# A change to a kernel

A Trainium2 kernel in raw Bass. Each change is traced through the code before it is run; then its result is given, and at the end why.

## The inputs

From the reference program:

~~~python
D_MODEL = 1024
BATCH = 1
SEQ = 256
DEPTH = 1
N_HEADS_A = 8
HEAD_DIM = 64
WIDTH_A = N_HEADS_A * HEAD_DIM
IDX_HEADS = 8
IDX_DIM = 64
TOPK_MAX = 256
N_HEADS_B = 8
WIDTH_B = N_HEADS_B * HEAD_DIM
N_BUCKETS = 32
MAX_DISTANCE = 128
PEER_HEADS = 8
N_KEYS = 128
N_EXPERTS = N_KEYS * N_KEYS
PEER_QDIM = 256
PEER_HALF = PEER_QDIM // 2
PEER_TOPK = 16
Q_BLOCK = 128
TOK_CHUNK = 128
EPS = 1e-6
IN_SPLIT_SIZES = (WIDTH_A, WIDTH_A, WIDTH_A,
                  IDX_HEADS * IDX_DIM, IDX_DIM, IDX_HEADS,
                  WIDTH_B, WIDTH_B, WIDTH_B,
                  D_MODEL, D_MODEL)
IN_WIDTH = 3 * WIDTH_A + IDX_HEADS * IDX_DIM + IDX_DIM + IDX_HEADS + 3 * WIDTH_B + 2 * D_MODEL
MEM_LEN = 256
CONV_CH = D_MODEL // 4
MOBA_WIDTH = D_MODEL // 2
N_MOBA_HEADS = MOBA_WIDTH // HEAD_DIM
GLA_WIDTH = D_MODEL // 4
N_GLA_HEADS = 4
GLA_DV = GLA_WIDTH // N_GLA_HEADS
GLA_DK = GLA_DV // 2
GLA_KEY_WIDTH = N_GLA_HEADS * GLA_DK
GLA_GATE_RANK = 16
GLA_CHUNK = 64
def setup_inputs(seed=0):
    out = dict(first_inputs(seed))
    for name, value in second_inputs(seed + 1).items():
        if name != "x":
            out[name + "_2"] = value
    return out
def setup_inputs(seed=0):
    import zlib
    import numpy as np
    out = dict(_drawn_inputs(seed))
    spreads = {}
    factors = {'b_ada': 3.869,
     'norm1_g': 3.13,
     'norm2_g': 2.907,
     'sc_conv_b_2': 6.102,
     'gla_b_gate_2': 8.0,
     'gla_norm_g_2': 4.015,
     'norm_xattn_g_2': 8.0,
     'norm_mem_g_2': 7.302,
     'ffn_conv_b_2': 23.552,
     'norm_ffn_g_2': 8.0}
    for name, (base, spread) in spreads.items():
        noise = np.random.default_rng([zlib.crc32(name.encode()), seed]).standard_normal(out[name].shape)
        drawn = base * np.exp(spread * noise) if base else spread * noise
        out[name] = __import__('jax').numpy.asarray(drawn.astype(out[name].dtype))
    for name, factor in factors.items():
        out[name] = (out[name] * factor).astype(out[name].dtype)
    return out
~~~

## The kernel

This version passes the check below. Parts that the changes do not touch are left out, as marked.

~~~python
import math
from contextlib import ExitStack
import numpy as np
import concourse.bass as bass
from concourse import mybir
from concourse.alu_op_type import AluOpType as ALU
ACT = mybir.ActivationFunctionType
F32 = mybir.dt.float32
U32 = mybir.dt.uint32
F32R = mybir.dt.float32r
BF16 = mybir.dt.bfloat16
AX = mybir.AxisListType.X
T = 256
# ... lines 14 to 41 left out
    def step(self, n=3):
# ... lines 43 to 52 left out
class Plan:
# ... lines 54 to 57 left out
    def add(self, name, n, where, kind="split"):
        for _ in range(n):
# ... lines 60 to 62 left out
            self.units.append((name, j, where, kind))
    def slots(self, sets):
        n = len(self.units)
        turn, last, uses = {}, {}, {}
        self.slot, self.use, self.slot_prev = [0] * n, [0] * n, [None] * n
        for i, (_, _, where, _) in enumerate(self.units):
            s = sets[where][turn.get(where, 0) % len(sets[where])]
            turn[where] = turn.get(where, 0) + 1
# ... lines 71 to 73 left out
    def buffers(self, ring_of, lead_of, late, free):
# ... lines 75 to 77 left out
        last, at, hi, raw = {}, {}, 0, 0
        order, newest, before = {}, None, ()
        for i, (_, _, _, kind) in enumerate(self.units):
# ... lines 81 to 87 left out
            if ring not in order:
                known = sorted((x for x in ring if x in before and x != newest), key=last.get)
                new = [x for x in ring if x not in before]
                order[ring] = ([x for x in new if x in free] + known + [x for x in ring if x == newest]
# ... lines 92 to 95 left out
            b = newest = order[ring][k % len(ring)]
# ... lines 97 to 120 left out
    def products(self, stages):
# ... lines 122 to 127 left out
        for s in stages:
            if s[0] == "lin":
                _, name, ncols, kt = s
                left = 0
                for p in range(ncols // 2):
                    for j in range(2):
                        for k in range(kt):
# ... lines 135 to 137 left out
                            end = j == 1 and k == kt - 1
# ... lines 139 to 248 left out
    return 2 * ((TB0 + g) // 2)
def rows_on_act(g):
    return g % 3 != 0
def rows_before(g):
    return g - (g + 2) // 3
def evac_counts():
    out, n = {}, {"A": 0, "V": 0}
    for name, blocks, eng, ins in EVAC:
        for p in range(blocks):
            n[eng] += ins
            out[name, p] = (eng, n[eng])
            if name == "u" and gated_before(p):
                n["V"] += 1
                out["gated", p] = ("V", n["V"])
    return out
def build(nc, A, out, scratch, x_kept):
    with ExitStack() as ctx:
        V, S, G, TE, SP = nc.vector, nc.scalar, nc.gpsimd, nc.tensor, nc.sync
        P = stream_plan()
        U = P.units
        EV = evac_counts()
        bank_of, att_bank = block_banks(), attention_banks()
        def sb(name, shape, dt=F32, where=ctx):
            return where.enter_context(nc.sbuf_tensor(name, shape, dt))
        def sem(name):
            return ctx.enter_context(nc.semaphore(name))
        ringb = sb("ringb", [128, 4, UNIT])
        split = sb("split", [128, 3, 2, UNIT], F32R)
        xT = sb("xT", [128, 8, T])
        H = sb("H", [128, 2, 8, T], F32R)
        cst = sb("cst", [128, 768])
        vecs = sb("vecs", [128, A["vecs"].shape[1]])
        mod = sb("mod", [128, 48])
        sm = sb("sm", [128, 160])
        cond = sb("cond", [128, 8])
        rT = sb("rT", [128, 5, T])
        banks = [ctx.enter_context(nc.psum_tensor(f"bank{i}", [128, 512], F32)) for i in range(8)]
        with ExitStack() as ph:
            far = sb("far", [128, 3, UNIT], where=ph)
            PA = sb("PA", [128, 20672], where=ph)
            Yb = sb("Yb", [128, 2, 4, T], F32R, where=ph)
            Ya = sb("Ya", [128, 2, 4, T], F32R, where=ph)
            zbuf = sb("zbuf", [128, 2, 3, 384], where=ph)
            split1 = sb("split1", [128, 1, 2, UNIT], F32R, where=ph)
            ada_acc = sb("ada_acc", [128, 2, UNIT], where=ph)
        with ExitStack() as ph:
            PR = sb("PR", [128, 128 * 256], where=ph)
            cpw = sb("cpw", [128, 640], where=ph)
            rt = sb("rt", [128, 3, 256], where=ph)
        far2 = sb("far2", [128, 6, UNIT])
        with ExitStack() as ph:
            Ym = sb("Ym", [128, 2, 8, T], F32R, where=ph)
            MH = sb("MH", [128, 2, 8, T], F32R, where=ph)
            PB = sb("PB", [128, 16384], where=ph)
            sc_g = sb("sc_g", [128, 1024], where=ph)
            split5 = sb("split5", [128, 2, UNIT], F32R, where=ph)
        with ExitStack() as ph:
            act_t = sb("act_t", [128, 2, 22, T], F32R, where=ph)
            split4 = sb("split4", [128, 4, 2, UNIT], F32R, where=ph)
            ftmp = sb("ftmp", [128, 4, 768], where=ph)
        def pieces(t, *sizes):
            at, got = 0, []
            for n in sizes:
                got.append(t[:, at:at + n])
                at += n
            assert at <= t.shape[1], at
            return got
        ident, ones, tri_gt = cst[:, 0:128], cst[:, 128:256], cst[:, 256:384]
        up_strict, bd64, iota = cst[:, 384:512], cst[:, 512:640], cst[:, 640:768]
        up2 = up_strict.rearrange("p (o i) -> p o i", o=1).broadcast_to((128, 2, 128))
        qiT, kiT, qaT, kaT, va, qbT, kbT, vb, sg, bm, madd, relw, sc_a = pieces(
            PA, 1024, 256, 1024, 1024, 1024, 1024, 1024, 1024, 4096, 3072, 384, 2304, 3072)
        qi3, qa3, ka3, va3, qb3, kb3, vb3 = (tri3(qiT, 4), tri3(qaT, 4), tri3(kaT, 4), tri3(va, 2), tri3(qbT, 4), tri3(kbT, 4), tri3(vb, 2))
        sg3, bm3 = tri3(sg, 16), tri3(bm, 8)
        relb, wk = relw[:, 0:2048], relw[:, 2048:2304]
        xs3 = tri3(relb, 8)
        ohs = sc_a[0:32, :]
        zs = [flat(zbuf[:, i, :, :]) for i in range(2)] + [relw[:, 0:1152], relw[:, 1152:2304]]
        zs = [[z[:, i * 384:(i + 1) * 384] for i in range(3)] for z in zs]
        def diagonals(z):
            return tri3(z, 3)[:, 0:3:2, :]
        P3 = PR[:, :].rearrange("p (i t) -> p i t", t=T)
        o96 = 96 * 256
        SC = PR[:, o96:o96 + 4096].rearrange("p (t c n) -> p t c n", t=2, c=16)
        cand = PR[:, o96 + 4096:o96 + 4352]
        cv2 = PR[:, o96 + 4352:o96 + 4608].rearrange("p (t n) -> p t n", t=2)
        tv = PR[:, o96 + 4608:o96 + 5120].rearrange("p (t c k) -> p t c k", t=2, c=16)
        ti = PR[:, o96 + 5120:o96 + 5632].rearrange("p (t c k) -> p t c k", t=2, c=16)
        tf = PR[:, o96 + 5632:o96 + 6144].rearrange("p (t c k) -> p t c k", t=2, c=16)
        eq = PR[:, o96 + 6144:o96 + 8192]
        qh = [PR[:, 22528 + i * 512:22528 + (i + 1) * 512] for i in range(3)]
        skt = PR[:, 80 * 256:80 * 256 + 2048]
        cpn = rT[:, 4, :]
        xTf = flat(xT[:, :, :])
        cp2, cpa = tri3(cpw[:, 0:256].bitcast(U32), 2), cpw[:, 256:384].bitcast(U32)
        gp = tri3(cpw[:, :].bitcast(BF16), 5)
        tb = [z.bitcast(BF16) for z in (flat(rT[:, 0:4, :]), xTf[:, 0:1024], xTf[:, 1024:2048])]
        t_row = [z[:, 0:512].rearrange("p (a i b) -> p a i b", a=2, b=2) for z in tb]
        t_gate = [z[:, 512:2048].rearrange("p (z a i b) -> p z a i b", z=3, a=2, b=2) for z in tb]
        t_col = [rt[:, i, :].bitcast(BF16).rearrange("p (a i b) -> p a i b", a=2, b=2) for i in range(2)]
        iota2 = rt[:, 2, 0:128].bitcast(BF16).rearrange("p (i b) -> p i b", b=2)
        g2 = PR[:, 80 * 256:80 * 256 + 256].rearrange("p (t n) -> p t n", t=2)
        cpf = PR[:, 81 * 256:81 * 256 + 512].rearrange("p (t z n) -> p t z n", t=2, z=2)
        Hf = H[:, :, :, :].rearrange("p a b c -> p (a b c)")
        cf = [(Hf[:, i * 512:i * 512 + 256], Hf[:, i * 512 + 256:i * 512 + 512]) for i in range(8)]
        xkT, xv, bmm, mqT, mkT, mv, ccT, uT, ctmp, gqk, goT, gv, lrT, sc_b, gt = pieces(
            PB, 512, 512, 3072, 1024, 1024, 1024, 512, 516, 512, 512, 512, 512, 256, 3072, 2560)
        mem3, bmm3 = tri3(bmm[:, 0:2048], 8), tri3(bmm, 8)
        fn, s2 = sc_b[:, 0:2048], sc_b[:, 2048:2304]
        gf2 = tri3(sc_g[:, 0:1024], 8)
        uv = tri3(uT, 2)
        xqT = ctmp
        slots = [ringb[:, i, :] for i in range(4)] + [far[:, i, :] for i in range(3)] + [far2[:, i, :] for i in range(6)]
        bufs = [(split[:, i, 0, :], split[:, i, 1, :]) for i in range(3)]
        last_buf = [(split5[:, 0, :], split5[:, 1, :])]
        bufs1 = bufs + [(split1[:, 0, 0, :], split1[:, 0, 1, :])] + 3 * [None] + last_buf
        bufs2 = bufs + [(split4[:, i, 0, :], split4[:, i, 1, :]) for i in range(4)] + last_buf
        XL0 = P.at["w2_xl", 0]
        def buf(n):
            return (bufs2 if n >= XL0 else bufs1)[P.buf[n]]
        VO = A["voff"]
        def vec(name, j, n=1):
            o = VO[name] + j
            return vecs[:, o:o + n]
        slot_in = [sem(f"slot_in{i}") for i in range(13)]
        vecs_in, cst_in, x_in, oh_in, rb_in, sk_in, mem_in, bmm_in, wg_in, bg_in, gc_in = (
            sem(n) for n in ("vecs_in", "cst_in", "x_in", "oh_in", "rb_in", "sk_in", "mem_in", "bmm_in", "wg_in", "bg_in", "gc_in"))
        skew_out, skew_in, y_out = sem("skew_out"), sem("skew_in"), sem("y_out")
        hi_done, lo_v, lo_g, pe_done, ev_a, ev_v = (sem(n) for n in ("hi_done", "lo_v", "lo_g", "pe_done", "ev_a", "ev_v"))
        cond_done, ada_done, ada_sum, mod_done, mod_prep = (sem(n) for n in ("cond_done", "ada_done", "ada_sum", "mod_done", "mod_prep"))
        sq_done, sq_add, sq_sum, rt_done, nw_done, r_done, n_t, n_hi, n_lo, n_keep = (
            sem(n) for n in ("sq_done", "sq_add", "sq_sum", "rt_done", "nw_done", "r_done", "n_t", "n_hi", "n_lo", "n_keep"))
        sq_pair = sem("sq_pair")
# ... lines 382 to 414 left out
        def unscaled(q):
            return (Ym, H, MH)[q - 3], 8 * (q - 3)
# ... lines 417 to 419 left out
        sq3 = tri3(fn, 8)
        def square_at(q, k):
            return sq3[:, k - 4, :] if q == 3 and k >= 4 else rT[:, square_row(q, k), :]
        def bias_a(h, t, W):
            a = 0 if t == 0 else 128
            return bm3[:, h:h + 3:2, a:a + W]
        def bias_m(h, t, W):
            a = 0 if t == 0 else 128
            return bmm3[:, h:h + 3:2, a:a + W]
        def lanes(t, n):
            return [t[:, z * 512:(z + 1) * 512] for z in range(n)]
        ATT_A = dict(heads=8, i0=0, l0=0, q=qa3, k=ka3, v=va3, bias=bias_a, nk=lambda t: t + 1, L=lanes(sc_a, 4), PT=lanes(sc_a[:, 2048:3072], 2), Y=Ya, y0=0)
        ATT_M = dict(heads=8, i0=8, l0=8, q=tri3(mqT, 4), k=tri3(mkT, 4), v=tri3(mv, 2), bias=bias_m, nk=lambda t: t + 1, L=lanes(sc_b, 4), PT=lanes(sc_b[:, 2048:3072], 2), Y=Ym, y0=2)
        ATT_X = dict(heads=4, i0=16, l0=16, q=tri3(xqT, 2), k=tri3(xkT, 2), v=tri3(xv, 2), bias=None, nk=lambda t: 2, L=lanes(sc_b, 4), PT=lanes(bmm, 4), Y=Ym, y0=0)
        def items(att):
            return [(pair, t, par) for pair in range(att["heads"] // 4) for t in range(2) for par in range(2)]
        def lane(att, it):
            z = it % 4
            return tri3(att["L"][z], 2), tri3(att["PT"][it % len(att["PT"])], 2), sm[:, 80 + 8 * z:88 + 8 * z]
        def tensor_program(t):
            jobs = Jobs()
            freed = [None] * 8
            st = {"pos": 0, "ada": 0, "sum": 0}
            def mm(o, l, r, start, stop):
                return TE.matmul(o, l, r, start=start, stop=stop, skip_group_check=True)
            def mm3(o, l, r, start, stop):
                mm(o, l[0], r[0], start, False)
                mm(o, l[0], r[1], False, False)
                return mm(o, l[1], r[0], False, stop)
            def claim(b):
                if freed[b]:
                    t.wait_ge(*freed[b])
                return banks[b]
            def ada_total():
                g, pending = divmod(st["ada"], 8)
                if pending or g == st["sum"]:
                    return
                st["sum"] = g
                b = ada_bank(g - 1)
                o = claim(b)
                t.wait_ge(ada_done, 8 * g)
                t.wait_ge(cst_in, 16)
                for j in range(8):
                    last = mm(o[:, j:j + 1], ada_acc[:, (g - 1) % 2, j * 128:(j + 1) * 128], ones[:, 0:1], True, True)
                last.then_inc(ada_sum, 1)
                freed[b] = (mod_done, g)
            def ada_unit():
                ada_total()
                st["pos"] += 1
                st["ada"] += 1
            def unit(name, conc=3):
                while U[st["pos"]][0] == "w_ada":
                    ada_unit()
                n = st["pos"]
                assert U[n][0] == name, (U[n], name)
                st["pos"] += 1
                jobs.step(conc)
                if P.lo_pool[n]:
                    t.wait_ge(lo_g, P.lo_no[n])
                else:
                    t.wait_ge(lo_v, P.lo_no[n])
                return buf(n)
            def lin(name, ncols, rhs, need, kt=8, conc=3, after_block=None, after_unit=None, both=False, order=range(8), alone=0, begin=0):
                left = n = 0
                for p in range(begin, ncols // 2):
                    b = None
                    if both and p == begin:
                        b = bank_of[name, p]
                        two = {}
                        steps = [(k, j) for j in range(2) for k in order[:alone]] + [(k, j) for k in order[alone:] for j in range(2)]
                        for k, j in steps:
                            if j not in two:
                                two[j] = unit(name, conc)
                                claim(b)
                            need(k)
                            wh, wl = two[j]
                            last = mm3(banks[b][:, j * T:(j + 1) * T], (wh[:, k * 128:(k + 1) * 128], wl[:, k * 128:(k + 1) * 128]), rhs(k),
                                       k == order[0] and j == 0, k == order[-1])
                            if k == order[-1]:
                                last.then_inc(pe_done, 1)
                        freed[b] = evac(name, p) if name != "w_up" else (f_t2, 2 * p + 2)
                        if after_block:
                            after_block(p)
                        continue
                    for j in range(2):
                        for k in range(kt):
                            if left == 0:
                                wh, wl = unit(name, conc)
                                left = 8
                            if b is None:
                                b = bank_of[name, p]
                                claim(b)
                            o = (8 - left) * 128
                            left -= 1
                            need(k)
                            last = mm3(banks[b][:, j * T:(j + 1) * T], (wh[:, o:o + 128], wl[:, o:o + 128]), rhs(k), k == 0, k == kt - 1)
                            if left == 0 or (j == 1 and k == kt - 1):
                                last.then_inc(pe_done, 1)
                            if left == 0 and after_unit:
                                after_unit(n)
                                n += 1
                    freed[b] = (f_t2, 2 * p + 2) if name == "w_up" else evac("gated" if ("gated", p) in EV and name == "u" else name, p)
                    if after_block:
                        after_block(p)
            def lin_nat(name, lhs, need, width):
                b2 = [bank_of[name, 0], bank_of[name, 1]]
                kk = UNIT // width
                for c in range(8 // kk):
                    wh, wl = unit(name)
                    for b in b2:
                        claim(b)
                    for ki in range(kk):
                        k = c * kk + ki
                        need(k)
                        w = slice(ki * width, (ki + 1) * width)
                        for tt in range(2):
                            last = mm3(banks[b2[tt]][:, 0:width], lhs(k, tt), (wh[:, w], wl[:, w]), k == 0, k == 7)
                    last.then_inc(pe_done, 1)
                for tt in range(2):
                    freed[b2[tt]] = evac(name, tt)
            def one(name, rhs, need, p=0):
                wh, wl = unit(name)
                b = bank_of[name, p]
                claim(b)
                for k in range(8):
                    need(k)
                    last = mm3(banks[b][:, 0:T], (wh[:, k * 128:(k + 1) * 128], wl[:, k * 128:(k + 1) * 128]), rhs(k), k == 0, k == 7)
                last.then_inc(pe_done, 1)
                freed[b] = evac(name, p)
            def of(X):
                return lambda k: (X[:, 0, k, :], X[:, 1, k, :])
            def of_t(X):
                return lambda k, tt: (X[:, 0, k, tt * 128:(tt + 1) * 128], X[:, 1, k, tt * 128:(tt + 1) * 128])
            hk, hkt = of(H), of_t(H)
            def normed(i):
                return lambda k: t.wait_ge(n_lo, 8 * scaled_before(i) + k + 1)
            def sum_up(q, src, first, last):
                mm(banks[7][:, 0:T], ones, src, first, last).then_inc(sq_sum, 1)
            def total(q):
                claim(7)
                t.wait_ge(cst_in, 16)
                t.wait_ge(sq_add, adds_before(q) + 5)
                sum_up(q, squares_sum, True, False)
                for k in (6, 7):
                    t.wait_ge(sq_done, 8 * q + k + 1)
                    sum_up(q, rT[:, square_row(q, k), :], False, k == 7)
                freed[7] = (r_done, q + 1) if q in (4, 6) else (n_t, 8 * scaled_before(q) + 8)
            def attend(att, need, need_v=None):
                y_banks = (2, 3)
                its = items(att)
                i0, l0, vN = att["i0"], att["l0"], att["v"]
                def scores(p):
                    two = (2 * p, 2 * p + 1)
                    for it in two:
                        claim(att_bank[i0 + it, "s"])
                    need()
                    for i in range(2):
                        for it in two:
                            pair, tt, par = its[it]
                            W = 128 * att["nk"](tt)
                            rows = slice(64 * par, 64 * par + 64)
                            b, h = att_bank[i0 + it, "s"], 4 * pair + par + 2 * i
                            last = mm(banks[b][:, i * 256:i * 256 + W], att["q"][rows, h // 2, tt * 128:(tt + 1) * 128],
# ... lines 583 to 586 left out
                def turned(it):
                    pair, tt, par = its[it]
                    nk = att["nk"](tt)
                    L, _, _ = lane(att, it)
# ... lines 591 to 598 left out
                def values(p):
# ... lines 600 to 607 left out
                    for i in range(2):
                        for k in range(nk):
                            for it in two:
                                pair, tt, par = its[it]
                                _, PT, _ = lane(att, it)
                                h = 4 * pair + par + 2 * i
                                last = mm(banks[y_banks[i]][64 * par:64 * par + 64, tt * 128:(tt + 1) * 128], vN[:, k, 64 * h:64 * h + 64],
# ... lines 615 to 640 left out
            def keep_busy(n):
                t.wait_ge(cst_in, 16)
                o = claim(5)
                for _ in range(n):
                    mm(o[:, 0:T], ident, cst[:, 0:T], True, True)
            def bias_tables(heads):
                for h in heads:
# ... lines 648 to 650 left out
                    mm(o[:, 0:384], ohs[:, 512 + 128 * h:640 + 128 * h], ohs[:, 0:384], True, True).then_inc(b_mm, 1)
# ... lines 652 to 668 left out
            lin("w_qi", 4, hk, mh, both=True)
            one("w_ki", hk, mh)
            def index_steps():
# ... lines 672 to 679 left out
                for tt in range(2):
                    W = 128 * (tt + 1)
                    for g in range(2):
# ... lines 683 to 686 left out
                        for i in range(2):
                            for par in range(2):
                                rows, h, b = slice(64 * par, 64 * par + 64), par + 4 * g + 2 * i, index_bank[2 * g + par]
                                last = mm(banks[b][:, i * 256:i * 256 + W], qi3[rows, h // 2, tt * 128:(tt + 1) * 128], kiT[rows, 0:W], True, True)
# ... lines 691 to 697 left out
            lin("w_qb", 4, hk, mh)
            lin("w_kb", 4, hk, mh)
            lin_nat("w_vb", hkt, mh, 512)
            def stick_steps():
                yield
                yield
                for w in range(2):
                    for i in range(4):
# ... lines 706 to 710 left out
                        mm(o[:, 0:256], kb3[r, h // 2, 0:128], qb3[r, h // 2, :], True, True)
                        mm(o[:, 256:384], kb3[r, h // 2, 128:256], qb3[r, h // 2, 128:256], True, True).then_inc(k_qk, 1)
# ... lines 713 to 715 left out
                    for i in range(4):
# ... lines 717 to 720 left out
                        mm(o[:, 0:256], tri_gt, z2[:, 0:256], True, False)
                        mm(o[:, 128:256], ones, z2[:, 256:384], False, True)
                        mm(o[:, 256:384], tri_gt, z2[:, 256:384], False, True).then_inc(k_cum, 1)
# ... lines 724 to 728 left out
                    for p in range(2):
                        yb = 6 + p
                        claim(yb)
                        for i in (2 * p, 2 * p + 1):
# ... lines 733 to 737 left out
                            mm(o[:, 0:256], vb3[:, 0, 64 * h:64 * h + 64], z1[:, 0:256], True, False)
                            mm(o[:, 128:256], vb3[:, 1, 64 * h:64 * h + 64], z1[:, 256:384], False, True).then_inc(k_av, 1)
# ... lines 740 to 742 left out
            lin("w_qa", 4, hk, mh)
            lin("w_ka", 4, hk, mh)
# ... lines 745 to 754 left out
            lin("w_g", 16, hk, mh)
            lin("w_pb", 8, of(Yb), lambda k: t.wait_ge(k_yl, k + 1), kt=4)
# ... lines 757 to 759 left out
            lin("w_pa", 8, of(Ya), lambda k: t.wait_ge(a_yl, k + 1), kt=4)
            lin("w_o", 8, hk, lambda k: t.wait_ge(mg_lo, k // 2 + 1), both=True, alone=6)
# ... lines 762 to 764 left out
            def key_scores(c):
# ... lines 766 to 770 left out
                for tt in range(2):
                    for j in range(2):
                        last = mm(o[:, (2 * tt + j) * 128:(2 * tt + j + 1) * 128], z[:, j * T + tt * 128:j * T + (tt + 1) * 128],
# ... lines 774 to 776 left out
            lin("w_pq", 16, hk, normed(1), both=True, after_block=lambda c: jobs.start(key_scores(c)))
# ... lines 778 to 785 left out
            def spread_gates(g):
# ... lines 787 to 792 left out
                for i in range(4):
                    a, b = divmod(i, 2)
                    for z in range(3):
                        last = mm(o[:, i * 128:(i + 1) * 128], t_row[g % 3][:, a, :, b], t_gate[g % 3][:, z, a, :, b], z == 0, z == 2)
# ... lines 797 to 802 left out
                    turn_routes(1)
                if 0 <= n - TB0 < 64:
                    spread_gates(n - TB0)
            lin("u", 128, hk, normed(1), after_unit=beside_u)
            jobs.finish()
            for b in range(4):
                claim(b)
            t.wait_ge(t_cp, 64)
            for i in range(128):
                if i == 85:
                    total(2)
                wh, wl = unit("v")
                t.wait_ge(c_lo, i + 1)
                hi, lo = cf[i % 8]
                for tt in range(2):
                    for d in range(2):
                        ts_, ds_ = slice(tt * 128, (tt + 1) * 128), slice(d * 512, (d + 1) * 512)
                        last = mm3(banks[2 * tt + d][:, :], (hi[:, ts_], lo[:, ts_]), (wh[:, ds_], wl[:, ds_]), i == 0, i == 127)
                last.then_inc(pe_done, 1)
            for i in range(4):
                freed[i] = (fn_a, i // 2 + 1) if i % 2 else (fn_v, i // 2 + 1)
            def memory(k, tt):
                return tuple(MH[:, z, k, tt * 128:(tt + 1) * 128] for z in range(2))
            def memory_keys(name):
                t.wait_ge(n_lo, 8 * 2 + 8)
                b = bank_of[name, 0]
                wh, wl = unit(name)
                claim(b)
                for k in range(8):
                    last = mm3(banks[b][:, 0:T], (wh[:, k * 128:(k + 1) * 128], wl[:, k * 128:(k + 1) * 128]), (MH[:, 0, k, :], MH[:, 1, k, :]), k == 0, k == 7)
                    if k == 7:
                        last.then_inc(pe_done, 1)
                        freed[b] = evac(name, 0)
                    yield
            def memory_values():
                b = bank_of["w2_xv", 0]
                for c in range(2):
                    wh, wl = unit("w2_xv")
                    claim(b)
                    for ki in range(4):
                        k = 4 * c + ki
                        for tt in range(2):
                            last = mm3(banks[b][:, tt * 256:(tt + 1) * 256], memory(k, tt), (wh[:, ki * 256:(ki + 1) * 256], wl[:, ki * 256:(ki + 1) * 256]), k == 0 and tt == 0, k == 7)
                        if ki == 3:
                            last.then_inc(pe_done, 1)
                        if k == 7:
                            freed[b] = evac("w2_xv", 0)
                        yield
            def fill(work, n):
                for _ in range(n):
                    next(work, None)
            keys = memory_keys("w2_xk")
            fill(keys, 5)
            for d in range(4):
                b = bank_of["fn", d]
                o = claim(b)
                t.wait_ge(fn_a, 2)
                t.wait_ge(fn_v, 2)
                for j in range(2):
                    for tt in range(2):
                        c = 2 * d + j
                        last = TE.transpose(o[:, j * T + tt * 128:j * T + (tt + 1) * 128], fn[:, tt * 1024 + c * 128:tt * 1024 + (c + 1) * 128], ident)
                last.then_inc(fn_t, 1)
                freed[b] = evac("fn", d)
            fill(keys, 3)
            claim(3)
            t.wait_ge(gf_done, 8)
            def sum_gained(k):
                t.wait_ge(sq_done, 8 * 3 + k + 1)
                mm(banks[3][:, 0:T], gf2[:, k, :], square_at(3, k), k == 0, k == 7).then_inc(s2_sum, 1)
            b = bank_of["w2_mq", 0]
            two = [unit("w2_mq") for j in range(2)]
            claim(b)
            def first_units(k):
                t.wait_ge(un_lo, k + 1)
                for j, (wh, wl) in enumerate(two):
                    last = mm3(banks[b][:, j * T:(j + 1) * T], (wh[:, k * 128:(k + 1) * 128], wl[:, k * 128:(k + 1) * 128]),
                               (Ym[:, 0, k, :], Ym[:, 1, k, :]), k == 0 and j == 0, k == 7)
                    if k == 7:
                        last.then_inc(pe_done, 1)
            for k in range(6):
                first_units(k)
                if k >= 2:
                    sum_gained(k - 2)
            for k in range(4, 8):
                sum_gained(k)
            freed[3] = (s2_cp, 1)
            claim(7)
            for i in range(4):
                if i < 2:
                    t.wait_ge(sq_add, adds_before(3) + i + 1)
                else:
                    t.wait_ge(sq_pair, i - 1)
                last = mm(banks[7][:, 0:T], ones, sq3[:, 4 + i, :], i == 0, i == 3)
            last.then_inc(sq_sum, 1)
            freed[7] = (n_keep, 8)
            freed[2] = (n_t, 8 * 3 + 8)
            for k in (6, 7):
                first_units(k)
            freed[b] = evac("w2_mq", 0)
            lin("w2_mq", 4, of(Ym), lambda k: t.wait_ge(un_lo, k + 1), begin=1)
            mh = normed(3)
            lin("w2_mk", 4, hk, mh, both=True, alone=4)
            lin_nat("w2_mv", hkt, mh, 512)
            def need_m():
                t.wait_ge(*evac("w2_mq", 1))
                t.wait_ge(*evac("w2_mk", 1))
            jobs.start(attend(ATT_M, need_m, lambda: t.wait_ge(*evac("w2_mv", 1))))
            one("w2_lr", hk, mh)
            def gla_steps():
# ... lines 913 to 920 left out
                for tt in range(2):
                    o_ = o[:, tt * 128:(tt + 1) * 128]
                    mm(o_, lrT[0:16, tt * 128:(tt + 1) * 128], gt[0:16, 1280:1408], True, False)
                    last = mm(o_, ones[0:1, :], gt[0:1, 1408:1536], False, True)
# ... lines 925 to 930 left out
                for tt in range(2):
                    last = mm(o[:, tt * 128:(tt + 1) * 128], la[:, tt * 128:(tt + 1) * 128], tri64, True, True)
# ... lines 933 to 937 left out
                for h in range(4):
                    if h >= 2:
                        t.wait_ge(g_p, h + 1)
                    for tt in range(2):
                        c = 256 * (h // 2) + tt * 128
                        last = mm(banks[6 + h % 2][:, c:c + 128], en[32 * h:32 * h + 32, tt * 128:(tt + 1) * 128],
# ... lines 944 to 953 left out
                for c in range(3):
                    r = slice(64 * (c % 2), 64 * (c % 2) + 64)
                    o = banks[6][:, 0:256] if c == 1 else banks[7][:, 128 * c:128 * c + 256]
                    mm(o, keN[r, (c // 2) * 128:(c // 2) * 128 + 128], gv[r, (c // 2) * 256:(c // 2) * 256 + 256],
# ... lines 958 to 960 left out
                for pr in range(2):
                    t.wait_ge(g_v, GV["S"] + 4)
                    b = 6 + pr
                    for tt in range(2):
                        for j in range(2):
                            h = 2 * pr + j
                            t.wait_ge(g_g, 2 * h + 2)
                            mm(banks[b][64 * j:64 * j + 64, tt * 128:(tt + 1) * 128], gv[:, tt * 256 + 64 * h:tt * 256 + 64 * h + 64],
                               AT[:, h, tt, :], tt == 0, False)
                    for c in range(1, 4):
                        last = mm(banks[b][:, c * 64:(c + 1) * 64], St[:, c - 1, pr * 128:(pr + 1) * 128], eb[:, c * 64:(c + 1) * 64], False, True)
# ... lines 972 to 974 left out
                mm(banks[6][:, :], bd64, gt[:, 0:512], True, True).then_inc(g_p, 1)
# ... lines 976 to 978 left out
            lin("w2_gk", 2, hk, mh)
            lin_nat("w2_gv", hkt, mh, 256)
            lin("w2_cc", 2, hk, mh)
            lin("w2_ch", 2, hk, mh)
            lin("w2_cb", 2, hk, mh)
            lin("w2_go", 2, hk, mh)
# ... lines 985 to 990 left out
                else:
                    t.wait_ge(g_v, GV["lo"])
            lin("w2_o", 8, of(Ym), mixed, both=True, order=(2, 3, 4, 5, 0, 1, 6, 7), alone=6)
            fill(memory_keys("w2_xl"), 8)
            total(4)
            for j in range(2):
                one("w2_xq", hk, lambda k: t.wait_ge(un_lo, 8 + k + 1), j)
            def need_x():
                t.wait_ge(*evac("w2_xq", 1))
                t.wait_ge(*evac("w2_xl", 0))
            values = memory_values()
            fill(values, 1)
            work = attend(ATT_X, need_x, lambda: t.wait_ge(*evac("w2_xv", 0)))
            next(work)
            fill(values, 4)
            next(work)
            fill(values, 1)
            next(work)
            fill(values, 2)
            for _ in work:
                pass
            lin("w2_xo", 8, of(Ym), lambda k: t.wait_ge(a_yl, 8 + k + 1), kt=2)
            b = bank_of["w_up", 0]
            for j in range(2):
                wh, wl = unit("w_up", 6)
                claim(b)
                for k in range(8):
                    t.wait_ge(un_lo, 16 + k + 1)
                    last = mm3(banks[b][:, j * T:(j + 1) * T], (wh[:, k * 128:(k + 1) * 128], wl[:, k * 128:(k + 1) * 128]),
                               (MH[:, 0, k, :], MH[:, 1, k, :]), k == 0, k == 7)
                    if (j, k) == (0, 5):
                        total(5)
                last.then_inc(pe_done, 1)
            freed[b] = (f_t2, 2)
            lin("w_up", 42, hk, normed(5), conc=6, both=True, begin=1)
            b = bank_of["w_up", 21]
            wh, wl = unit("w_up", 6)
            claim(b)
            for k in range(8):
                last = mm3(banks[b][:, 0:T], (wh[:, k * 128:(k + 1) * 128], wl[:, k * 128:(k + 1) * 128]), hk(k), k == 0, k == 7)
            last.then_inc(pe_done, 1)
            lin("w_dn", 8, of(act_t), lambda k: t.wait_ge(f_lo, k + 1), kt=22)
            total(6)
            assert st["pos"] == len(U)
        def scalar_program(s):
            jobs = Jobs()
            st = {"pos": 0}
            def splits():
                for m in P.hi_at[st["pos"]]:
                    s.wait_ge(slot_in[P.slot[m]], 16 * P.use[m])
                    if P.buf_prev[m] is not None:
                        s.wait_ge(pe_done, P.unit_no[P.buf_prev[m]])
                    if P.buf[m] == 7:
                        s.wait_ge(c_lo, 128)
                    elif m >= XL0 and P.buf[m] >= 3:
                        s.wait_ge(ev_v, EV["w2_o" if P.buf[m] < 5 else "w2_xo", 3][1])
                    S.copy(buf(m)[0], slots[P.slot[m]]).then_inc(hi_done, 1)
                st["pos"] += 1
            def unit(name, conc=3):
                while U[st["pos"]][0] == "w_ada":
                    splits()
                assert U[st["pos"]][0] == name, (U[st["pos"]], name)
                splits()
                jobs.step(conc)
            def units(name, n, conc=3):
                for _ in range(n):
                    unit(name, conc)
            def take_out(name, p):
                s.wait_ge(pe_done, P.block_no[name, p])
# ... lines 1060 to 1114 left out
            def hi_of(i):
                return MH[:, 0, :, :] if i == 2 else H[:, 0, :, :]
# ... lines 1117 to 1128 left out
            def attend(att, first_need):
# ... lines 1130 to 1144 left out
                def turned(it):
                    pair, tt, par = its[it]
                    W = 128 * att["nk"](tt)
                    _, PT, _ = lane(att, it)
# ... lines 1149 to 1268 left out
            for c in range(4):
                unit("w_pa")
                s.wait_ge(mg_sum, c + 1)
                S.copy(flat(H[:, 0, 2 * c:2 * c + 2, :]), sg[:, c * 512:(c + 1) * 512]).then_inc(mg_hi, 1)
# ... lines 1273 to 1395 left out
            def gla_steps():
# ... lines 1397 to 1441 left out
                S.copy(flat(Ym[:, 0, 6:8, :]), oF).then_inc(g_a, 1)
# ... lines 1443 to 1449 left out
            S.copy(flat(Ym[:, 0, 0:2, :]), ctmp).then_inc(cv_hi, 1)
# ... lines 1451 to 1511 left out
        def vector_program(v):
# ... lines 1513 to 1585 left out
            def norm_steps(i, src, gain, shift=None):
                for j in range(8 if shift is None else 10):
# ... lines 1588 to 1592 left out
                    if shift is not None and j >= 2:
                        v.wait_ge(n_hi, 8 * scaled_before(i) + j - 1)
                        V.scalar_tensor_tensor(out=H[:, 1, j - 2, :], in0=rT[:, ROW[(j - 2) % 4], :], scalar=shift(j - 2),
                                               in1=H[:, 0, j - 2, :].bitcast(F32), op0=ALU.add, op1=ALU.subtract).then_inc(n_lo, 1)
# ... lines 1597 to 1705 left out
            for j in range(8):
                v.wait_ge(n_hi, j + 1)
                V.scalar_tensor_tensor(out=H[:, 1, j, :], in0=xs3[:, j, :], scalar=mod[:, j:j + 1],
                                       in1=H[:, 0, j, :].bitcast(F32), op0=ALU.add, op1=ALU.subtract).then_inc(n_lo, 1)
# ... lines 1710 to 1810 left out
            for c in range(4):
# ... lines 1812 to 1818 left out
                V.tensor_tensor(flat(H[:, 1, 2 * c:2 * c + 2, :]), g, flat(H[:, 0, 2 * c:2 * c + 2, :]).bitcast(F32), ALU.subtract).then_inc(mg_lo, 1)
# ... lines 1820 to 1833 left out
            def route_steps():
# ... lines 1835 to 1863 left out
                for tt in range(2):
                    cv, cp = cv2[:, tt, :], cp2[:, tt, :]
                    for h in range(0, 8, 2):
                        two = [(cand, h), (eq[:, 0:256], h + 1)]
                        behind(0)
                        for cd, x in two:
                            a0 = tv[:, tt, 2 * x, :].rearrange("p (k o) -> p k o", o=1).broadcast_to((128, 16, 16))
                            a1 = tv[:, tt, 2 * x + 1, :].rearrange("p (o k) -> p o k", o=1).broadcast_to((128, 16, 16))
# ... lines 1872 to 1892 left out
                    V.tensor_tensor(g2[:, tt, :].rearrange("p (h k) -> p h k", h=8), cv3, cv3[:, :, 0:1].broadcast_to((128, 8, 16)),
                                    ALU.subtract).then_inc(rt_d, 1)
                e3, e4 = eq.rearrange("p (a i) -> p a i", i=16), eq.rearrange("p (h k i) -> p h k i", h=8, k=16)
                io = iota[:, 0:16].rearrange("p (o i) -> p o i", o=1).broadcast_to((128, 128, 16))
                for tt in range(2):
# ... lines 1898 to 1909 left out
                    rc.up(V.tensor_tensor(cv3, g3, sm[:, 112:120].rearrange("p (h o) -> p h o", o=1).broadcast_to((128, 8, 16)), ALU.mult))
# ... lines 1911 to 1913 left out
                    for s2 in range(2):
                        ps_ = cpf[:, tt, s2, :].rearrange("p (a o) -> p a o", o=1).broadcast_to((128, 128, 16))
                        tk = tf[:, tt, s2:16:2, :].rearrange("p h (o i) -> p h o i", o=1).broadcast_to((128, 8, 16, 16))
# ... lines 1917 to 1935 left out
            def of_four(x, g):
                return x[:, 4 * g:4 * g + 4].rearrange("p (a o b) -> p a o b", a=2, o=1).broadcast_to((128, 2, 128, 2))
            cols2 = iota2.rearrange("p (a i) b -> p a i b", a=1).broadcast_to((128, 2, 128, 2))
            def parts_of_gates():
# ... lines 1940 to 1949 left out
                V.tensor_copy(iota2, iota.rearrange("p (i b) -> p i b", b=1).broadcast_to((128, 128, 2))).then_inc(t_p, 1)
# ... lines 1951 to 2032 left out
            def take_queries(p):
                v.wait_ge(r_kept, 1)
                V.tensor_tensor(tri3(mqT[:, p * 512:(p + 1) * 512], 2), tri3(take_out("w2_mq", p), 2),
                                s2.rearrange("p (a t) -> p a t", a=1).broadcast_to((128, 2, T)), ALU.mult).then_inc(ev_v, 1)
# ... lines 2037 to 2056 left out
            def gla_steps():
# ... lines 2058 to 2063 left out
                hm2 = gt[:, 1664:1668].rearrange("p (h o) -> p h o", o=1).broadcast_to((128, 4, 64))
# ... lines 2065 to 2114 left out
                V.tensor_tensor(flat(Ym[:, 1, 6:8, :]), oF, flat(Ym[:, 0, 6:8, :]).bitcast(F32), ALU.subtract).then_inc(g_v, 1)
# ... lines 2116 to 2141 left out
            V.tensor_tensor(flat(Ym[:, 1, 0:2, :]), ctmp, flat(Ym[:, 0, 0:2, :]).bitcast(F32), ALU.subtract).then_inc(cv_lo, 1)
# ... lines 2143 to 2205 left out
            for c in range(22):
                units("w_up", 2 if c < 21 else 1, 6)
                if c == 0:
                    o = tri3(take_out("w_up", 0), 2)
                    v.wait_ge(r_kept, 2)
                    V.tensor_tensor(o, o, rT[:, 1, :].rearrange("p (a t) -> p a t", a=1).broadcast_to((128, 2, T)), ALU.mult).then_inc(f_r, 1)
# ... lines 2212 to 2221 left out
        def gpsimd_program(g):
# ... lines 2223 to 2246 left out
            def norm_steps(i):
                for j in range(8):
                    tmp = rT[:, ROW[j % 4], :]
                    both = MH if i == 2 else H
# ... lines 2251 to 2258 left out
            for h in range(8):
                G.tensor_copy(ohs[:, 512 + 128 * h:640 + 128 * h], ohs[:, 384 + h:385 + h].broadcast_to((32, 128))).then_inc(b_rep, 1)
# ... lines 2261 to 2347 left out
        def sync_program(y):
            for n, (name, j, where, kind) in enumerate(U):
# ... lines 2350 to 2357 left out
                if where == "far2":
                    y.wait_ge(c_lo, 73)
                per = max(A[name].shape[2] // UNIT, 1)
# ... lines 2361 to 2382 left out
def bucket(n):
# ... lines 2384 to 2386 left out
    return np.where(n < me, n, np.minimum(large, 31))
def constants():
    p = np.arange(128)
    f = np.float32
    cst = np.concatenate([
        np.eye(128), np.ones((128, 128)), (p[:, None] > p[None, :]), (p[None, :] > p[:, None]),
        (p[:, None] // 64 == p[None, :] // 64), np.broadcast_to(p[None, :], (128, 128))], 1).astype(f)
# ... lines 2394 to 2404 left out
    for h in range(8):
        slope = f(2.0 ** -(h + 1))
        for t in range(2):
            q_, k_ = 128 * t + p[:, None], np.arange(128 * (t + 1))[None, :]
            v = np.where(q_ >= k_, -(slope * (q_ - k_).astype(f)), NEG)
            bmm[:, h, (0 if t == 0 else 128):(128 if t == 0 else 384)] = v
    return cst, oh, gc, bmm
def tiles(w, kt, per):
    K, N = w.shape
    a = w.reshape(kt, 128, N // 128, 128).transpose(2, 1, 0, 3).reshape(N // 128 // per, per, 128, kt * 128)
    return np.ascontiguousarray(a.transpose(0, 2, 1, 3).reshape(N // 128 // per, 128, per * kt * 128))
# ... lines 2416 to 2422 left out
def lay_out(i):
# ... lines 2424 to 2430 left out
    pad = lambda a, n: np.concatenate([a, np.zeros((a.shape[0], n - a.shape[1]), a.dtype)], 1)
# ... lines 2432 to 2476 left out
    for name, a in parts:
        voff[name] = n
        n += a.shape[1]
# ... lines 2480 to 2482 left out
def kernel(**inputs):
# ... lines 2484 to 2488 left out
    for name, a in arrays.items():
        A[name] = nc.dram_tensor(f"in_{name}", a.shape, mybir.dt.from_np(a.dtype), kind="ExternalInput").ap()
# ... lines 2491 to 2499 left out
~~~

## The check

Each version is built for the chip and then run in the instruction-level simulator with its race detector on. The run must end, and the outputs must be finite and agree with the reference within bounds. A version can fail by a data race, a semaphore race, a deadlock, NaN or inf, wrong values, a read of memory that it has not written, or a refusal by the build. The simulator fills memory that was never written with NaN and refuses most reads of bytes that still belong to an earlier tile. The race detector takes semaphore waits and drains, with what follows from them, as order. Queue order serves between TensorE's matmuls and transposes, except in the row-tile case below; on another engine it does not order a compute instruction's write after an earlier compute instruction's read, whatever the distance. It also counts as data races, when nothing orders them, two engines on one PSUM bank and 32-partition quadrant, reads included; two matmuls from different row tiles of one tiling mode into one bank and quadrant; and two Pool instructions in which different Q7 cores both read or both write the same 16 partitions, the cores being counted from each operand's start partition. A wait on an engine's compute instruction covers its earlier compute instructions. Most reads of SBUF or PSUM bytes last written under another tensor's name are refused, padding included.

## Change 1, to the kernel above

~~~diff
--- before.py
+++ after.py
@@ -446,6 +446,15 @@
                 mm(o, l[0], r[0], start, False)
                 mm(o, l[0], r[1], False, False)
                 return mm(o, l[1], r[0], False, stop)
+            def twice(o, n=2):
+                return o.rearrange("p (z i) -> p z i", z=1).broadcast_to((128, n, o.shape[1]))
+            def mm_wide(o, w, x, start, stop):
+                if start:
+                    mm(o, w[0], x[:, 0, :], True, False)
+                    mm(o, w[0], x[:, 1, :], False, False)
+                else:
+                    mm(twice(o), w[0], x, False, False)
+                return mm(o, w[1], x[:, 0, :], False, stop)
             def claim(b):
                 if freed[b]:
                     t.wait_ge(*freed[b])
@@ -493,8 +502,8 @@
                                 claim(b)
                             need(k)
                             wh, wl = two[j]
-                            last = mm3(banks[b][:, j * T:(j + 1) * T], (wh[:, k * 128:(k + 1) * 128], wl[:, k * 128:(k + 1) * 128]), rhs(k),
-                                       k == order[0] and j == 0, k == order[-1])
+                            last = mm_wide(banks[b][:, j * T:(j + 1) * T], (wh[:, k * 128:(k + 1) * 128], wl[:, k * 128:(k + 1) * 128]), rhs(k),
+                                           k == order[0] and j == 0, k == order[-1])
                             if k == order[-1]:
                                 last.then_inc(pe_done, 1)
                         freed[b] = evac(name, p) if name != "w_up" else (f_t2, 2 * p + 2)
@@ -512,7 +521,7 @@
                             o = (8 - left) * 128
                             left -= 1
                             need(k)
-                            last = mm3(banks[b][:, j * T:(j + 1) * T], (wh[:, o:o + 128], wl[:, o:o + 128]), rhs(k), k == 0, k == kt - 1)
+                            last = mm_wide(banks[b][:, j * T:(j + 1) * T], (wh[:, o:o + 128], wl[:, o:o + 128]), rhs(k), k == 0, k == kt - 1)
                             if left == 0 or (j == 1 and k == kt - 1):
                                 last.then_inc(pe_done, 1)
                             if left == 0 and after_unit:
@@ -543,11 +552,11 @@
                 claim(b)
                 for k in range(8):
                     need(k)
-                    last = mm3(banks[b][:, 0:T], (wh[:, k * 128:(k + 1) * 128], wl[:, k * 128:(k + 1) * 128]), rhs(k), k == 0, k == 7)
+                    last = mm_wide(banks[b][:, 0:T], (wh[:, k * 128:(k + 1) * 128], wl[:, k * 128:(k + 1) * 128]), rhs(k), k == 0, k == 7)
                 last.then_inc(pe_done, 1)
                 freed[b] = evac(name, p)
             def of(X):
-                return lambda k: (X[:, 0, k, :], X[:, 1, k, :])
+                return lambda k: X[:, :, k, :]
             def of_t(X):
                 return lambda k, tt: (X[:, 0, k, tt * 128:(tt + 1) * 128], X[:, 1, k, tt * 128:(tt + 1) * 128])
             hk, hkt = of(H), of_t(H)
@@ -829,7 +838,7 @@
                 wh, wl = unit(name)
                 claim(b)
                 for k in range(8):
-                    last = mm3(banks[b][:, 0:T], (wh[:, k * 128:(k + 1) * 128], wl[:, k * 128:(k + 1) * 128]), (MH[:, 0, k, :], MH[:, 1, k, :]), k == 0, k == 7)
+                    last = mm_wide(banks[b][:, 0:T], (wh[:, k * 128:(k + 1) * 128], wl[:, k * 128:(k + 1) * 128]), MH[:, :, k, :], k == 0, k == 7)
                     if k == 7:
                         last.then_inc(pe_done, 1)
                         freed[b] = evac(name, 0)
@@ -876,8 +885,8 @@
             def first_units(k):
                 t.wait_ge(un_lo, k + 1)
                 for j, (wh, wl) in enumerate(two):
-                    last = mm3(banks[b][:, j * T:(j + 1) * T], (wh[:, k * 128:(k + 1) * 128], wl[:, k * 128:(k + 1) * 128]),
-                               (Ym[:, 0, k, :], Ym[:, 1, k, :]), k == 0 and j == 0, k == 7)
+                    last = mm_wide(banks[b][:, j * T:(j + 1) * T], (wh[:, k * 128:(k + 1) * 128], wl[:, k * 128:(k + 1) * 128]),
+                                   Ym[:, :, k, :], k == 0 and j == 0, k == 7)
                     if k == 7:
                         last.then_inc(pe_done, 1)
             for k in range(6):
@@ -1016,8 +1025,8 @@
                 claim(b)
                 for k in range(8):
                     t.wait_ge(un_lo, 16 + k + 1)
-                    last = mm3(banks[b][:, j * T:(j + 1) * T], (wh[:, k * 128:(k + 1) * 128], wl[:, k * 128:(k + 1) * 128]),
-                               (MH[:, 0, k, :], MH[:, 1, k, :]), k == 0, k == 7)
+                    last = mm_wide(banks[b][:, j * T:(j + 1) * T], (wh[:, k * 128:(k + 1) * 128], wl[:, k * 128:(k + 1) * 128]),
+                                   MH[:, :, k, :], k == 0, k == 7)
                     if (j, k) == (0, 5):
                         total(5)
                 last.then_inc(pe_done, 1)
@@ -1027,7 +1036,7 @@
             wh, wl = unit("w_up", 6)
             claim(b)
             for k in range(8):
-                last = mm3(banks[b][:, 0:T], (wh[:, k * 128:(k + 1) * 128], wl[:, k * 128:(k + 1) * 128]), hk(k), k == 0, k == 7)
+                last = mm_wide(banks[b][:, 0:T], (wh[:, k * 128:(k + 1) * 128], wl[:, k * 128:(k + 1) * 128]), hk(k), k == 0, k == 7)
             last.then_inc(pe_done, 1)
             lin("w_dn", 8, of(act_t), lambda k: t.wait_ge(f_lo, k + 1), kt=22)
             total(6)
~~~

### Trace

1. The diff, hunk by hunk.
   - `twice` and `mm_wide` are added beside `mm3`. `twice(o)` is a PSUM view with a step-0 middle dim.
   - `lin`, `both` branch: `mm3` becomes `mm_wide`, with `start` only at `k == order[0] and j == 0`.
   - `lin`, plain branch: the same swap, with `start` at `k == 0` for each j.
   - `one`: the same swap. `of(X)` now returns `X[:, :, k, :]` instead of a pair of views.
   - `memory_keys` (MH), `first_units` (Ym), the first `w_up` block (MH) and the last `w_up` block (H): the same swap.
   - No semaphore, bank, slot or buffer is renamed. `then_inc` is still on the returned matmul.

2. Shapes. `o` is `banks[b][:, j * T:(j + 1) * T]`, that is [128, 256]. `rearrange("p (z i) -> p z i", z=1)` gives [128, 1, 256], and `broadcast_to((128, n, o.shape[1]))` gives [128, 2, 256] with middle step 0. `x` is `X[:, :, k, :]` of `H [128, 2, 8, T]`, so [128, 2, 256] with step 2048 elements. For `act_t` the step is 22 * 256 = 5632, and for Ya and Yb it is 1024. All fit a 16-bit step. The element counts match at 512.

3. Is the operand legal? The moving operand has 512 columns, which is the Trainium skill's limit. The output names 512 elements but spans 1 KiB, from byte 0 or 1024 of one 2 KiB bank. Dim 0 still steps exactly one row, and the later step is 0, so no other partition or bank is reached. Both operands stay F32R tensors of the same names. No rule in the Trainium skill forbids a repeated PSUM address in a matmul; its warning about repeated destinations concerns DMA writes.

4. Does every caller now hand over the right type? `lin` and `one` receive `hk`, `of(Yb)`, `of(Ya)`, `of(Ym)` and `of(act_t)`, all made by `of`. The last `w_up` block passes `hk(k)` to `mm_wide`. `lin_nat` uses `hkt` from `of_t`, still a pair, and still calls `mm3`. `memory_values` uses `memory(k, tt)`, a tuple, with `mm3`. The `v` loop uses its own pairs. No printed caller mixes the forms.

5. Are the low halves present when the wide matmul reads them? The wide read touches `x[:, 1]` in the same instruction as `x[:, 0]`. `need(k)` precedes each product: `normed(1)` waits `n_lo`, `w_pb` waits `k_yl`, `w_pa` waits `a_yl`, `w_o` waits `mg_lo` at `k // 2 + 1`, `w_dn` waits `f_lo`. `memory_keys` waits `n_lo` 24 before its loop; `first_units` waits `un_lo` k + 1; the first `w_up` block waits 16 + k + 1. Each low write follows the high write (the Vector code waits `n_hi` before it writes `H[:, 1, j, :]`). The old `mm3` read both halves after the same wait, so the set of bytes is unchanged.

6. Arithmetic in the plain branch, block p, j = 0.
   - k = 0: start is true, so `w[0]·x[:, 0]` goes with start, `w[0]·x[:, 1]` without, then `w[1]·x[:, 0]`. This equals `mm3`.
   - k = 4: the bits of columns 0..255 are set. The wide matmul sends columns 0..255 (high) and then 256..511 (low) to the same 256 addresses, each adding; then `w[1]·x[:, 0]` adds.
   - k = 7: the same, with stop on the last one. Three products per k are summed, as before.

7. Could the start matmul lose a term? With start on a wide matmul the second pass could overwrite the first. `if start:` splits exactly that case into two matmuls, so it does not arise.

8. The `both` branch, j = 1, first k. Here `start` is False, because the j = 0 matmul has cleared the whole bank's bits. Columns 256..511 have clear bits when `mm(twice(o), w[0], x, False, False)` runs. Is the high product lost? By the Trainium skill's PSUM page, a matmul without `first_mm` overwrites where the bit is clear and sets it, and adds where it is set, element by element. Streaming goes one moving column per cycle, so column 256 meets an address whose bit column 0 set 256 columns earlier. Pass one overwrites, pass two adds. The sum is right under that rule. If bits were sampled once per instruction, the first pass would vanish here; the page's per-element wording speaks against it. The j = 1 first k of `first_units` is the same case.

9. Could a repeated address be dropped in step 6 as well, as in a gather-add-scatter of the whole tile? The page's per-element accumulate describes one element at a time, and 256 columns separate the two visits. The Trainium skill does not discuss a step-0 matmul output by name, so this remains the open risk.

10. Order and races. All touched matmuls stay on TensorE with K = 128, one row tile, so queue order serves. `claim(b)` still precedes each block, and `freed[b]` is unchanged. `pe_done` sits on the last `w[1]` matmul, after the wide one; the same number of increments occurs. The skill states that matmuls complete in program order, so the increment covers the wide one for evacuation and for buffer reuse alike.

11. Rounding. The order of the three terms per element is unchanged (high-high, high-low, low-high), so fp32 sums match the old ones. No new source of NaN appears: every bit-clear address is overwritten first.

12. Weighing. No missing wait, wrong index or size was found. The riskiest new access is `mm(twice(o), w[0], x, False, False)`, above all on clear bits at j = 1. It is carried by the per-element overwrite-then-add rule, with `if start:` covering the one case that rule would spoil. The forecast is a pass; should it fail, wrong values from a lost high product would come first, with a refusal of the step-0 output behind it.

Verdict before the run: it passes the check (chance of passing: 64 in 100).

### Result

The version was refused by the build.

~~~text
AssertionError: Matmult output 0 (bank0): the access pattern [[512, 128], [0, 2], [1, 256]] ([step, count] pairs, steps in elements) names some elements more than once. No semaphore wait can go between two writes of one instruction, and bass does not define which of them stays (an accumulating DMA loses additions). Name each element once, or split the instruction into several, each waiting for the one before to complete.
  line 678, in tensor_program: lin("w_qi", 4, hk, mh, both=True)
  line 505, in lin: last = mm_wide(banks[b][:, j * T:(j + 1) * T], (wh[:, k * 128:(k + 1) * 128], wl[:, k * 128:(k + 1) * 128]), rhs(k),
  line 456, in mm_wide: mm(twice(o), w[0], x, False, False)
  line 444, in mm: return TE.matmul(o, l, r, start=start, stop=stop, skip_group_check=True)
~~~

## Why change 1 failed

Another version passed the same check. Against the failing version (the hunks that bear on the fault; 4 others are left out):

~~~diff
--- before.py
+++ after.py
@@ -446,15 +452,6 @@
                 mm(o, l[0], r[0], start, False)
                 mm(o, l[0], r[1], False, False)
                 return mm(o, l[1], r[0], False, stop)
-            def twice(o, n=2):
-                return o.rearrange("p (z i) -> p z i", z=1).broadcast_to((128, n, o.shape[1]))
-            def mm_wide(o, w, x, start, stop):
-                if start:
-                    mm(o, w[0], x[:, 0, :], True, False)
-                    mm(o, w[0], x[:, 1, :], False, False)
-                else:
-                    mm(twice(o), w[0], x, False, False)
-                return mm(o, w[1], x[:, 0, :], False, stop)
             def claim(b):
                 if freed[b]:
                     t.wait_ge(*freed[b])
@@ -502,8 +499,8 @@
                                 claim(b)
                             need(k)
                             wh, wl = two[j]
-                            last = mm_wide(banks[b][:, j * T:(j + 1) * T], (wh[:, k * 128:(k + 1) * 128], wl[:, k * 128:(k + 1) * 128]), rhs(k),
-                                           k == order[0] and j == 0, k == order[-1])
+                            last = mm3(banks[b][:, j * T:(j + 1) * T], (wh[:, k * 128:(k + 1) * 128], wl[:, k * 128:(k + 1) * 128]), rhs(k),
+                                       k == order[0] and j == 0, k == order[-1])
                             if k == order[-1]:
                                 last.then_inc(pe_done, 1)
                         freed[b] = evac(name, p) if name != "w_up" else (f_t2, 2 * p + 2)
@@ -521,7 +518,7 @@
                             o = (8 - left) * 128
                             left -= 1
                             need(k)
-                            last = mm_wide(banks[b][:, j * T:(j + 1) * T], (wh[:, o:o + 128], wl[:, o:o + 128]), rhs(k), k == 0, k == kt - 1)
+                            last = mm3(banks[b][:, j * T:(j + 1) * T], (wh[:, o:o + 128], wl[:, o:o + 128]), rhs(k), k == 0, k == kt - 1)
                             if left == 0 or (j == 1 and k == kt - 1):
                                 last.then_inc(pe_done, 1)
                             if left == 0 and after_unit:
@@ -552,11 +549,11 @@
                 claim(b)
                 for k in range(8):
                     need(k)
-                    last = mm_wide(banks[b][:, 0:T], (wh[:, k * 128:(k + 1) * 128], wl[:, k * 128:(k + 1) * 128]), rhs(k), k == 0, k == 7)
+                    last = mm3(banks[b][:, 0:T], (wh[:, k * 128:(k + 1) * 128], wl[:, k * 128:(k + 1) * 128]), rhs(k), k == 0, k == 7)
                 last.then_inc(pe_done, 1)
                 freed[b] = evac(name, p)
             def of(X):
-                return lambda k: X[:, :, k, :]
+                return lambda k: (X[:, 0, k, :], X[:, 1, k, :])
             def of_t(X):
                 return lambda k, tt: (X[:, 0, k, tt * 128:(tt + 1) * 128], X[:, 1, k, tt * 128:(tt + 1) * 128])
             hk, hkt = of(H), of_t(H)
@@ -838,7 +835,7 @@
                 wh, wl = unit(name)
                 claim(b)
                 for k in range(8):
-                    last = mm_wide(banks[b][:, 0:T], (wh[:, k * 128:(k + 1) * 128], wl[:, k * 128:(k + 1) * 128]), MH[:, :, k, :], k == 0, k == 7)
+                    last = mm3(banks[b][:, 0:T], (wh[:, k * 128:(k + 1) * 128], wl[:, k * 128:(k + 1) * 128]), (MH[:, 0, k, :], MH[:, 1, k, :]), k == 0, k == 7)
                     if k == 7:
                         last.then_inc(pe_done, 1)
                         freed[b] = evac(name, 0)
@@ -885,8 +882,8 @@
             def first_units(k):
                 t.wait_ge(un_lo, k + 1)
                 for j, (wh, wl) in enumerate(two):
-                    last = mm_wide(banks[b][:, j * T:(j + 1) * T], (wh[:, k * 128:(k + 1) * 128], wl[:, k * 128:(k + 1) * 128]),
-                                   Ym[:, :, k, :], k == 0 and j == 0, k == 7)
+                    last = mm3(banks[b][:, j * T:(j + 1) * T], (wh[:, k * 128:(k + 1) * 128], wl[:, k * 128:(k + 1) * 128]),
+                               (Ym[:, 0, k, :], Ym[:, 1, k, :]), k == 0 and j == 0, k == 7)
                     if k == 7:
                         last.then_inc(pe_done, 1)
             for k in range(6):
@@ -1025,8 +1022,8 @@
                 claim(b)
                 for k in range(8):
                     t.wait_ge(un_lo, 16 + k + 1)
-                    last = mm_wide(banks[b][:, j * T:(j + 1) * T], (wh[:, k * 128:(k + 1) * 128], wl[:, k * 128:(k + 1) * 128]),
-                                   MH[:, :, k, :], k == 0, k == 7)
+                    last = mm3(banks[b][:, j * T:(j + 1) * T], (wh[:, k * 128:(k + 1) * 128], wl[:, k * 128:(k + 1) * 128]),
+                               (MH[:, 0, k, :], MH[:, 1, k, :]), k == 0, k == 7)
                     if (j, k) == (0, 5):
                         total(5)
                 last.then_inc(pe_done, 1)
@@ -1036,7 +1033,7 @@
             wh, wl = unit("w_up", 6)
             claim(b)
             for k in range(8):
-                last = mm_wide(banks[b][:, 0:T], (wh[:, k * 128:(k + 1) * 128], wl[:, k * 128:(k + 1) * 128]), hk(k), k == 0, k == 7)
+                last = mm3(banks[b][:, 0:T], (wh[:, k * 128:(k + 1) * 128], wl[:, k * 128:(k + 1) * 128]), hk(k), k == 0, k == 7)
             last.then_inc(pe_done, 1)
             lin("w_dn", 8, of(act_t), lambda k: t.wait_ge(f_lo, k + 1), kt=22)
             total(6)
~~~

The deciding rule comes from the message: a matmul's output access pattern may not name an element twice. The Trainium skill's rows against a repeated destination concern DMAs only.

`twice(o)` makes [128, 256] into [128, 1, 256], and `broadcast_to((128, n, o.shape[1]))` gives the middle dim count 2 and step 0. The message prints exactly that: `[[512, 128], [0, 2], [1, 256]]`, so 512 named elements over 256 addresses per partition.

The failing call is `lin("w_qi", 4, hk, mh, both=True)`. There `alone=0`, so the steps begin (k=0, j=0), (k=0, j=1). The first has `start` true and takes the two narrow matmuls. The second has `start` false, since it needs `j == 0`, and issues `mm(twice(o), w[0], x, False, False)`. By that count it is the first wide matmul, likely the one refused, on columns 256 to 511 of the bank. The message prints no offset. `skip_group_check=True` in `mm` did not lift this check.

The repair deletes `twice` and `mm_wide` and restores `mm3` at all seven calls, with `of` again returning a pair. Each matmul then names each output element once, and the two products are separate instructions. That removes the repeated output itself.

On a chip. The build refuses this version, so no program exists and nothing reaches a chip.

The trace in hindsight. Step 3 is the wrong one. It worked out the output correctly, "names 512 elements but spans 1 KiB", and then closed on "No rule in the Trainium skill forbids a repeated PSUM address in a matmul". Absence of a rule was taken as legality, and the skill's warning about a DMA destination named more than once was set aside because it concerns DMA writes. It was assumed, unchecked, that the builder accepts a step-0 output. The printed `broadcast_to((128, n, o.shape[1]))`, used as `o` of `TE.matmul`, already showed the repeat.

Steps 6, 8 and 9 carried the error on: they argued how accumulation would treat the second visit, when the instruction is never built. Step 9 called it "the open risk", yet step 12 put refusal behind wrong values, although a build check comes before any value. Step 5 passed over the last `w_up` block, whose loop has no wait; the preceding `lin("w_up", 42, hk, normed(5), ...)` waits for all eight k on the same queue. The shapes in step 2 hold, and the trace named no second fault.

To carry over. When a change passes a broadcast or step-0 view as the output of a matmul, count the named elements against the distinct addresses: this builder refuses an output that names an element twice, even where PSUM accumulation seems to give the repeat a meaning.
